# A change to a kernel

A Trainium2 kernel in Tile. Each change is traced through the code before it is run; then its result is given, and at the end why.

## The inputs

From the reference program:

~~~python
D_MODEL = 1024
BATCH = 1
SEQ = 512
DEPTH = 2
N_MIXERS = 2
N_GLA = (DEPTH + 1) // 2
N_NSA = DEPTH // 2
NORM_EPS = 1e-6
ROPE_THETA = 10000.0
NEG = -1e30
BIG = 1e9
GLA_HEADS = 4
GLA_DK = D_MODEL // 2 // GLA_HEADS
GLA_DV = D_MODEL // GLA_HEADS
GLA_QK = GLA_HEADS * GLA_DK
GLA_V = GLA_HEADS * GLA_DV
GLA_GATE_RANK = 16
GLA_GATE_NORMALIZER = 16.0
GLA_CHUNK = 64
GLA_IN = 2 * GLA_QK + GLA_V + GLA_GATE_RANK + GLA_V
NSA_HEADS = 16
NSA_GROUPS = 4
NSA_HPG = NSA_HEADS // NSA_GROUPS
NSA_DH = D_MODEL // NSA_HEADS
NSA_Q = NSA_HEADS * NSA_DH
NSA_KV = NSA_GROUPS * NSA_DH
CMP_BLOCK = 32
CMP_STRIDE = 16
CMP_HIDDEN = 256
SEL_BLOCK = 64
SEL_TOP = 16
WINDOW = 512
Q_BLOCK = 64
NSA_IN = NSA_Q + 6 * NSA_KV + 3 * NSA_HEADS + NSA_Q
DEPTH_2 = 1
N_HEADS = 16
HEAD_DIM = D_MODEL // N_HEADS
D_ATTN = N_HEADS * HEAD_DIM
BLOCK_Q = 128
SB_SCALE = HEAD_DIM ** -0.5
POOL_WINDOWS = (2, 4, 8, 16)
N_POOL_GROUPS = len(POOL_WINDOWS)
D_POOL = D_MODEL
IN_COLS = sum(SPLITS)
def setup_inputs(seed=0):
    out = dict(first_inputs(seed))
    for name, value in second_inputs(seed + 1).items():
        if name != "x":
            out[name + "_2"] = value
    return out
def setup_inputs(seed=0):
    import zlib
    import numpy as np
    out = dict(_drawn_inputs(seed))
    spreads = {}
    factors = {'gla_b_gk': 7.328,
     'nsa_b_gate': 8.0,
     'nsa_pe_k': 8.0,
     'nsa_pe_v': 2.81,
     'norm_gain_2': 8.0,
     'b_ada_2': 8.0,
     'pool_scale_2': 8.0}
    for name, (base, spread) in spreads.items():
        noise = np.random.default_rng([zlib.crc32(name.encode()), seed]).standard_normal(out[name].shape)
        drawn = base * np.exp(spread * noise) if base else spread * noise
        out[name] = __import__('jax').numpy.asarray(drawn.astype(out[name].dtype))
    for name, factor in factors.items():
        out[name] = (out[name] * factor).astype(out[name].dtype)
    return out
~~~

## The kernel

This version passes the check below. Parts that the changes do not touch are left out, as marked.

~~~python
import math
from contextlib import ExitStack
import numpy as np
import concourse.bass as bass
import concourse.tile as tile
from concourse import mybir
from concourse.masks import make_identity
from concourse._compat import with_exitstack
F32 = mybir.dt.float32
F32R = mybir.dt.float32r
BF16 = mybir.dt.bfloat16
I32 = mybir.dt.int32
# ... lines 13 to 15 left out
P = 128
T = 512
D = 1024
KC = D // P
NB = T // P
# ... lines 21 to 37 left out
def sb_steps(at=(2, 2, 2, 4)):
    seq = [("w", 0, 0)]
    for g in range(4):
        for n, step in enumerate((None, ("w", g, 1), ("pv", g, 0), ("w", g + 1, 0), ("pv", g, 1))):
            if step and step[1] < 4:
                seq.append(step)
            for pos, (kind, gg) in zip(at, (("q", g + 1), ("k", g + 1), ("v", g + 1), ("za", g))):
                if pos == n and gg < 4 and (kind, gg) != ("v", 1):
                    seq.append((kind, gg))
# ... lines 47 to 52 stand in the diff
_n = 0
for _name, _w in (("pre0", 8), ("post0", 8), ("pre1", 8), ("post1", 8), ("gain2", 8), ("pscale", 8),
                  ("fgain", 8), ("bada", 24), ("bgk", 4), ("hnorm", 2), ("inv", 1)):
# ... lines 56 to 59 left out
def tile_kernel(ctx, tc, xT, pos, vecs, w_gla, w_glr, w_gk, w_gla_out, w_nsa, w_tok, w_nsa_out, b_gate,
                pe_k, pe_v, ck1, cv1, ck2, cv2, cvec, w_ada, w_in2, pool_w, w_ba, w_bb, w_o2, out, dbg=None):
    nc = tc.nc
    V, S, G, TE = nc.vector, nc.scalar, nc.gpsimd, nc.tensor
    cp = ctx.enter_context(tc.tile_pool(name="consts", bufs=1))
    wp = ctx.enter_context(tc.tile_pool(name="weights", bufs=2))
    dp = ctx.enter_context(tc.tile_pool(name="dram", bufs=1, space=bass.MemoryType.DRAM))
    ps = ctx.enter_context(tc.tile_pool(name="psum", bufs=2, space=bass.MemoryType.PSUM))
    def f32(ap):
        return ap.bitcast(F32)
# ... lines 70 to 72 left out
        if dbg is not None and name in dbg:
# ... lines 74 to 78 left out
    def load_x(c, t0):
        nc.sync.dma_start(x[:, c:c + 2, t0:t0 + 256], xT[:, c:c + 2, t0:t0 + 256])
    def vc(name, i=0):
        o = VEC[name][0] + i
        return vec[:, o:o + 1]
    ones = cp.tile([P, P], F32, name="ones")
    V.memset(ones, 1.0)
    ident = cp.tile([P, P], F32, name="ident")
    make_identity(nc, ident)
    ident_b = cp.tile([P, P], BF16, name="ident_b")
    V.tensor_copy(ident_b, ident)
    neg = cp.tile([P, P], BF16, name="neg")
    negs = cp.tile([P, P], BF16, name="negs")
    for t_, base in ((neg, 0), (negs, -1)):
        G.memset(t_, 0.0)
        G.affine_select(t_, t_, pattern=[[-1, P]], compare_op=ALU.is_ge, fill=NEG, base=base,
                        channel_multiplier=1)
# ... lines 96 to 99 left out
    def load_unit(src, u, n=256, pool=None):
        hi = (pool or wp).tile([P, KC, n], F32R, tag="wh", name="w_hi")
        lo = (pool or wp).tile([P, KC, n], F32R, tag="wl", name="w_lo")
        h = n // 2
        for j in range(2):
            raw = wp.tile([P, KC, h], F32, tag="wr", name="w_raw", bufs=2)
            nc.sync.dma_start(raw, src[2 * u + j])
            s = slice(j * h, j * h + h)
            S.copy(hi[:, :, s], raw)
# ... lines 109 to 119 stand in the diff
    for o_, w_ in ((28, w_bb), (24, w_ba)):
# ... lines 121 to 140 stand in the diff
        wh, wl = unit
        s = slice(j * P, j * P + m)
        ts = slice(t0, t0 + tn)
        for k in range(KC):
# ... lines 145 to 148 left out
        wh, wl = unit
# ... lines 150 to 155 left out
        ts = slice(t0, t0 + tn)
# ... lines 157 to 174 left out
        V.tensor_scalar(t.bitcast(I32), v.bitcast(I32), 1, None, op0=ALU.logical_shift_right)
        V.tensor_scalar(y.bitcast(I32), t.bitcast(I32), -1, 0x5F3759DF, op0=ALU.mult, op1=ALU.add)
        V.tensor_scalar(h, v, -0.5, None, op0=ALU.mult)
        for _ in range(3):
# ... lines 179 to 182 left out
    class Squares:
# ... lines 184 to 187 left out
        def add(self, c, src, **kw):
            if c == 0:
                S.activation(self.acc, src, AF.Square, **kw)
                return
            q = npl.tile([P, 256], F32, tag="sq" + self.tag, name="sq", bufs=2)
# ... lines 193 to 206 stand in the diff
            TE.matmul(r[:, b * P:(b + 1) * P], ones, d, start=True, stop=True)
        return r[:, :256]
    def split_h(c, ts, tmp):
        S.copy(hH[:, c, ts], tmp)
# ... lines 211 to 215 left out
    rT = cp.tile([P, T], F32, name="rT")
# ... lines 217 to 220 left out
    def reload(pool, src, c, ts):
        r = pool.tile([P, 2, 256], F32, tag="xr", name="xr", bufs=2)
        nc.sync.dma_start(r, src[:, c:c + 2, ts])
        return r
    def boundary(wsrc, gain, xsrc, gain2, mods=None, keep=None):
        for t0 in HALVES:
# ... lines 227 to 237 stand in the diff
                    sq.add(m, p[:, :256])
                    S.activation(x[:, m, ts], p[:, :256], AF.Copy, scale=vc(gain, m))
            def post(t0, sq):
                ts = slice(t0, t0 + 256)
# ... lines 242 to 284 left out
    def rope_tables(after):
        with tc.tile_pool(name="rope", bufs=1) as rp:
# ... lines 287 to 333 left out
    with tc.tile_pool(name="gla", bufs=1) as gp:
        w_hi = wp.tile([P, KC, 272], F32R, tag="wh", name="w_hi")
# ... lines 336 to 353 stand in the diff
        wgk = gp.tile([16, 512], F32, name="wgk")
        nc.sync.dma_start(wgk, w_gk)
        keep = gp.tile([P, 8, 64], F32, name="keep")
        G.memset(keep, 1.0)
        G.memset(keep[:, :, 0:1], 0.0)
        glrT = gp.tile([16, T], F32, name="glrT")
        GV = [gp.tile([P, NB, 256], F32, tag="gv", name="gv", bufs=2) for h in range(2)]
        uvs.append(unit(w_gla, 4))
        for c in range(0, KC, 2):
# ... lines 363 to 369 stand in the diff
                V.tensor_scalar(gv[:, tb], pv[:, :256], rc[:, tb:tb + 1], None, op0=ALU.mult)
# ... lines 371 to 377 stand in the diff
            ts = slice(t0, t0 + 256)
            if t0:
                sq = Squares("x")
                for c in range(KC):
                    scaled_split(c, ts, vc("pre0", c))
                for c in range(KC):
                    sq.add(c, x[:, c, ts])
            gla_v(0, uvs[0], GV[0], (t0 // P, t0 // P + 1), lambda: row_scales(t0, sq))
# ... lines 386 to 392 stand in the diff
            S.activation(e1, e1, AF.Exp, scale=-1.0)
            S.activation(e1, e1, AF.Ln, bias=1.0)
            ls = gp.tile([P, T], F32, tag="ls", name="ls", bufs=2)
            V.tensor_scalar(ls, pu, vc("bgk", h), 0.0, op0=ALU.add, op1=ALU.min)
            V.tensor_sub(ls, ls, e1)
# ... lines 398 to 403 left out
        def gla_q(h, uq):
            b = B[h]
# ... lines 406 to 412 stand in the diff
                                   op1=ALU.mult)
            dec = gp.tile([P, NB, 2], F32, tag="dec", name="dec", bufs=2)
            S.activation(dec.rearrange("p a b -> p (a b)"), b[:, :, 63], AF.Exp, scale=1.0 / 16)
            qi = gp.tile([P, NB, 2, 64], F32, tag="qi", name="qi", bufs=2)
            G.tensor_copy(qi[:, :, 0], qe[:, :, 0])
# ... lines 418 to 421 left out
        def gla_k(h, uk, dec):
            b = B[h]
            ex2 = gp.tile([P, T], F32, tag="ex", name="ex2", bufs=2)
            S.activation(ex2, b.rearrange("p c i -> p (c i)"), AF.Exp, scale=-1.0 / 16)
            G.tensor_mul(ex2, ex2, rT)
            ex3 = gp.tile([P, 8, 64], F32, tag="ex3", name="ex3", bufs=2)
            V.tensor_sub(ex3, b[:, :, 63:64].to_broadcast([P, 8, 64]), b)
# ... lines 429 to 435 stand in the diff
            kb = gp.tile([P, NB, 2, 64], F32, tag="kb", name="kb", bufs=2)
            V.tensor_mul(ke.rearrange("p a b i -> p (a b i)"), pk, ex2)
            V.tensor_mul(kd.rearrange("p a b i -> p (a b i)"), pk, ex3f)
            G.tensor_copy(kb[:, :, 1], kd[:, :, 1])
            V.tensor_mul(kb[:, :, 0], kd[:, :, 0], dec[:, :, 1:2].to_broadcast([P, NB, 64]))
            return ke, kd, kb
# ... lines 442 to 448 stand in the diff
            qe, qi, dec, db = HQ[h]
            ke, kd, kb = HK[h]
            St = gp.tile([P, 256], F32, tag="St", name="St", bufs=2)
# ... lines 452 to 458 stand in the diff
                aT = gp.tile([P, P], F32, tag="aT", name="aT", bufs=2)
                G.memset(aT[64:128, 0:64], 0.0)
                V.tensor_copy(aT[0:64], pa[0:64, 0:128])
# ... lines 462 to 468 stand in the diff
                scr = gp.tile([P, 256], F32, tag="scr", name="scr", bufs=2)
# ... lines 470 to 480 stand in the diff
                        V.tensor_copy(Sn, pst[:, :256])
                    else:
                        V.scalar_tensor_tensor(Sn, St, db[:, a:a + 1], pst[:, :256], op0=ALU.mult, op1=ALU.add)
                    St = Sn
            V.tensor_scalar(ss, ss, 1.0 / 256, EPS, op0=ALU.mult, op1=ALU.add)
            y = rsqrt(ss[:], NB)
            for a in range(NB):
                G.tensor_scalar(on[:, a], on[:, a], y[:, a:a + 1], 0.0, op0=ALU.mult, op1=ALU.add)
            ON[h] = on
        def gla_gate(h):
            on = ON[h]
# ... lines 492 to 498 stand in the diff
                V.scalar_tensor_tensor(gz[:, c], pt, vc("hnorm", j), gz[:, c], op0=ALU.mult, op1=ALU.mult)
        adas = ExitStack()
        steps = ada_steps(adas.enter_context(tc.tile_pool(name="ada", bufs=1)), gz[:, 3, T - 1:T])
        def ada(n):
            for _ in range(n):
                next(steps, None)
        HQ, HK = {}, {}
# ... lines 506 to 541 left out
    with tc.tile_pool(name="nsa", bufs=1) as gp:
# ... lines 543 to 546 left out
        G.affine_select(cmask, cmask, pattern=[[P, NB], [-16, 32]], compare_op=ALU.is_ge, fill=NEG, base=-31,
                        channel_multiplier=1)
        rv = gp.tile([P, 1], F32, name="rv")
        G.memset(rv, 1.0)
        G.affine_select(rv, rv, pattern=[[0, 1]], compare_op=ALU.is_ge, fill=0.0, base=-31, channel_multiplier=1)
# ... lines 552 to 555 left out
        G.memset(vcm, 0.0)
        gates = gp.tile([P, NB, 48], F32, name="gates")
        og = x
# ... lines 559 to 565 stand in the diff
                rest()
            for i, (_, tb, p, _) in enumerate(jobs):
                u = i // 2
                nv = 280 if u == 0 else 232
                V.tensor_scalar(vv[:, tb, u * 280:u * 280 + nv], p[:, :nv], rc[:, tb:tb + 1], None, op0=ALU.mult)
# ... lines 571 to 577 left out
        def rope(p1, p2):
# ... lines 579 to 583 left out
            V.tensor_mul(tm2, p1, sinT)
            V.tensor_mul(tm, p2, sinT)
            V.tensor_mul(r2, p2, cosT)
            V.tensor_sub(r1, r1, tm)
# ... lines 588 to 602 stand in the diff
            def load_w1(src, m):
                t_ = xp.tile([P, 16, P], F32, tag="cw1", name="cw1", bufs=2)
                nc.sync.dma_start(t_, src[m])
                return t_
            w1k = [load_w1(ck1, m) for m in range(2)]
            STK = []
            for which, ped in enumerate((pe_k, pe_v)):
                st = xp.tile([P, 4, T], F32, tag="cst", name="cst", bufs=2)
                if which == 0:
                    r1, r2 = rope_unit(4)
                    for g in range(4):
                        for i, t_ in enumerate((r1, r2)):
                            nc.sync.dma_start(st[32 * i:32 * i + 32, g], t_[32 * g:32 * g + 32])
# ... lines 616 to 622 stand in the diff
                pe = xp.tile([P, 16], F32, tag="pe", name="pe", bufs=2)
                nc.sync.dma_start(pe, ped)
                stv = st[:, :, 0:496].rearrange("p g (c i) -> p g c i", i=16)
                for g in range(4):
                    S.copy(st[64:128, g, 0:496], st[0:64, g, 16:512])
                    V.tensor_add(stv[:, g], stv[:, g], pe[:, None, :].to_broadcast([P, 31, 16]))
                STK.append(stv)
            def compress(which, w1s, w2d):
                stv = STK[which]
                hid = xp.tile([P, 2, 4, 32], F32, tag="hid", name="hid", bufs=2)
# ... lines 633 to 639 stand in the diff
                    S.activation(hid[:, m, :, 0:31], ph[:, :124].rearrange("p (g c) -> p g c", g=4), AF.Silu)
# ... lines 641 to 654 stand in the diff
                                          stop=(m == 1), tile_position=(0, 32 * i))
                        for i in range(4):
                            s = slice(32 * i, 32 * i + 32)
                            V.tensor_copy(vcm[s, g, i], pg[s, :64])
            compress(0, w1k, ck2)
            compress(1, [load_w1(cv1, m) for m in range(2)], cv2)
        for br in range(2):
            r1, r2 = rope_unit(5 + br)
            for g in range(4):
                t_ = stack(r1, r2, g)
                S.copy(K2[0:64, g, br], t_)
                V.tensor_sub(K2[64:128, g, br], t_, f32(K2[0:64, g, br]))
        with tc.tile_pool(name="nsa_at", bufs=1) as tp:
            OFF = [0, 128, 384, 768]
            QS = {}
            def nsa_q(g):
                r1, r2 = rope_unit(g)
                Q, Qf = [], []
# ... lines 673 to 685 stand in the diff
                sc = tp.tile([P, T], F32, tag="cmp", name="csc", bufs=3)
                S.copy(sc, pc)
# ... lines 688 to 694 stand in the diff
                for qb in range(NB):
                    V.tensor_add(Pc[:, qb], pt[:, qb * P:(qb + 1) * P].rearrange("p (i c) -> p i c", i=4),
                                 cmask[:, qb:qb + 1].to_broadcast([P, 4, 32]))
                Pcf = Pc.rearrange("p a i c -> p (a i) c")
                st1 = tp.tile([P, 16], F32, tag="st1", name="st1")
# ... lines 700 to 702 left out
                st2 = tp.tile([P, NB, 4], F32, tag="st2", name="st2")
                st2f = st2.rearrange("p a i -> p (a i)")
                V.tensor_reduce(st2f, Pcf, axis=AX.X, op=ALU.add)
                V.reciprocal(st2f, st2f)
                V.tensor_mul(st2, st2, gates[:, :, 12 * g:12 * g + 12].rearrange("p a (i b) -> p a i b",
# ... lines 708 to 714 stand in the diff
                S.copy(PcT, pt2)
                return PcT
# ... lines 717 to 731 stand in the diff
                        TE.matmul(pp[:, :, n - P:n], ident_b, neg[:, None, :].to_broadcast([P, 2, P]),
                                  start=False, stop=True)
                        parts = [(pp[:, b], b) for b in range(2)]
                        V.tensor_reduce(nmx[:, qb], pp, axis=AX.X, op=ALU.max, negate=True)
# ... lines 736 to 742 stand in the diff
                            V.tensor_reduce(nmx[:, qb, b:b + 1], p[:, :n], axis=AX.X, op=ALU.max, negate=True)
                            parts.append((p[:, :n], b))
# ... lines 745 to 768 stand in the diff
                            V.tensor_copy(ph[:, :n], pt[:, :n])
                        ops.append(ph)
                    for b in range(2):
                        o = 64 * b
                        vs = slice(b * 256 + g * 64, b * 256 + g * 64 + 64)
# ... lines 774 to 782 left out
                t1 = tp.tile([64, T], F32, tag="t1", name="t1", bufs=1)
                S.copy(t1, pv[64:128, :])
                V.tensor_add(x[o:o + 64, c], t1, pv[0:64, :])
            def nsa_z(g):
# ... lines 787 to 793 stand in the diff
                    S.activation(zz, zz, AF.Silu)
                    V.tensor_mul(x[:, c], x[:, c], zz)
            PB, PC = {}, {}
# ... lines 797 to 812 left out
    with tc.tile_pool(name="sb_qk", bufs=1) as qp, tc.tile_pool(name="sb_v", bufs=2) as vp, ExitStack() as later:
        gp = None
        zero = vp.tile([P, 1], F32, name="zero", bufs=1)
        G.memset(zero, 0.0)
        OFF = [0, 128, 384, 768]
        TQ, TK, SV = {}, {}, {}
        def sb_v(g, uv, tbs):
# ... lines 820 to 831 stand in the diff
                if i // 2 not in SV:
                    SV[i // 2] = vp.tile([P, NB, 256], F32, tag="SV", name="SV", bufs=2)
                V.tensor_copy(SV[i // 2][:, tb], p[:, :256])
# ... lines 835 to 847 stand in the diff
                    S.copy(q[64:128, ts], f32(q[0:64, ts]))
# ... lines 849 to 860 stand in the diff
        done = set()
# ... lines 862 to 868 stand in the diff
                if (g, j) in done:
                    V.tensor_mul(zt, p, zt)
                    V.tensor_mul(x[:, c], x[:, c], zt)
# ... lines 872 to 910 stand in the diff
                        V.tensor_copy(ph[:, :n], pt[:, :n])
                    ops[i] = ph
# ... lines 913 to 916 left out
            c = 2 * g + pr
            done.add((g, pr))
            if g in done:
                V.tensor_mul(x[:, c], pv, x[:, c])
# ... lines 921 to 938 stand in the diff
                sb_v(g, unit(w_in2, 8 + g), range(NB))
            else:
                {"q": sb_q, "k": sb_k, "za": sb_za}[kind](g, unit(w_in2, base[kind] + g))
        dump("sb_og", x[:])
    with tc.tile_pool(name="br", bufs=1) as gp:
# ... lines 944 to 948 left out
        G.iota(icnt, pattern=[[1, 16]], base=1, channel_multiplier=0, allow_small_or_imprecise_dtypes=True)
        V.reciprocal(icnt, icnt)
        DD, PW = {}, {}
        def pool_diff(g):
            win = WINDOWS[g]
            uu = unit(w_in2, 16 + g)
            pw = gp.tile([P, 2, 256], F32, tag="zt", name="pw", bufs=4)
            nc.sync.dma_start(pw, pool_w[:, g])
# ... lines 957 to 963 stand in the diff
                cur = u0
                sh = 1
                while sh < win:
                    nx = gp.tile([P, T], F32, tag="us", name="us", bufs=3)
# ... lines 968 to 971 left out
                d = gp.tile([P, T], F32, tag="us", name="ud", bufs=3)
# ... lines 973 to 983 left out
        def pool_out(g):
            dH, dL, pwh, pwl = DD[g]
# ... lines 986 to 997 stand in the diff
                    TE.matmul(pm, pwh[:, k, js], dL[:, k], start=False, stop=False)
                    TE.matmul(pm, pwl[:, k, js], dH[:, k], start=False, stop=(k == 1))
                V.scalar_tensor_tensor(zt, pm, vc("pscale", c), zt, op0=ALU.mult, op1=ALU.mult)
                S.copy(pH[:, c], zt)
# ... lines 1002 to 1007 left out
        for c in range(KC):
            S.copy(aH[:, c], x[:, c])
            V.tensor_sub(aL[:, c], x[:, c], f32(aH[:, c]))
        def merge(src_m, src_w, oH, oL, add):
            for i in range(4):
# ... lines 1013 to 1019 stand in the diff
                    sgs.append(sg)
# ... lines 1021 to 1027 stand in the diff
                        V.tensor_add(x[:, m], x[:, m], sg)
                    else:
                        V.tensor_mul(x[:, m], p2, sg)
# ... lines 1031 to 1035 left out
    with tc.tile_pool(name="wout", bufs=2) as pool:
        us = [unit(w_o2, u) for u in range(2)] + [load_unit(w_o2, u, pool=pool) for u in (2, 3)]
        for t0 in HALVES:
            ts = slice(t0, t0 + 256)
            sq = Squares("o")
# ... lines 1041 to 1054 stand in the diff
    w = np.asarray(w)
    k, m = w.shape
# ... lines 1057 to 1059 left out
def layout(inp):
# ... lines 1061 to 1079 left out
    us = [rot(w[:, 256 * j:256 * j + 256]) for j in range(4)]
# ... lines 1081 to 1101 left out
def kernel(**inputs):
# ... lines 1103 to 1107 left out
    for name in ARGS:
        arrays[f"in_{name}_dram"] = a[name]
        args.append(nc.dram_tensor(f"in_{name}_dram", a[name].shape, mybir.dt.from_np(a[name].dtype),
                                   kind="ExternalInput").ap())
    args.append(nc.dram_tensor("out_0_dram", (P, KC, T), F32, kind="ExternalOutput").ap())
# ... lines 1113 to 1117 left out
~~~

## The check

Each version is built for the chip and then run in the instruction-level simulator with its race detector on. The run must end, and the outputs must be finite and agree with the reference within bounds. A version can fail by a data race, a semaphore race, a deadlock, NaN or inf, wrong values, a read of memory that it has not written, or a refusal by the build. The simulator fills memory that was never written with NaN and refuses most reads of bytes that still belong to an earlier tile. Tile gives a tile its slot at its first write; tiles of one tag take their slots in the order in which the code first writes them, while other ready work may be reordered; a deadlock over slots is found when the kernel is built. The race detector takes semaphore waits and drains, with what follows from them, as order. Queue order serves between TensorE's matmuls and transposes, except in the row-tile case below; on another engine it does not order a compute instruction's write after an earlier compute instruction's read, whatever the distance. It also counts as data races, when nothing orders them, two engines on one PSUM bank and 32-partition quadrant, reads included; two matmuls from different row tiles of one tiling mode into one bank and quadrant; and two Pool instructions in which different Q7 cores both read or both write the same 16 partitions, the cores being counted from each operand's start partition. A wait on an engine's compute instruction covers its earlier compute instructions. Most reads of SBUF or PSUM bytes last written under another tensor's name are refused, padding included.

## Change 1, to the kernel above

~~~diff
--- before.py
+++ after.py
@@ -47,6 +47,12 @@
     return seq
 BND = ((0, 1), (1, 3))
 ADA = (2, 2, 2, 2, 2, 2)
+DEPTH = 1
+PB_ = {"pj": 2, "sc": 3, "tr": 2, "pv": 1}
+BF = {"sg": 3, "be": 2, "sf": 2, "SW": 4, "PTs": 4, "SQ": 6, "SK": 6, "PTn": 3, "PB": 4, "e1": 2, "Q2": 4, "stk": 4}
+KST = 4
+WLP = 0
+FP = ()
 NSA_STEPS = nsa_steps(1, 6)
 SB_STEPS = sb_steps((0, 1, 2, 3))
 VEC = {}
@@ -109,11 +115,11 @@
             V.tensor_sub(lo[:, :, s], raw, f32(hi[:, :, s]))
         return hi, lo
     ORDER = [(w_gla, u) for u in (4, 7, 8, 0, 2, 5, 6, 1, 3, 9, 10)]
-    ORDER += [(w_gla_out, 0), (w_gla_out, 1), (w_tok, 0), (w_tok, 1)]
+    ORDER += [(w_gla_out, 0), (w_gla_out, 1), None, (w_tok, 0), (w_tok, 1)]
     ORDER += [(w_nsa, u) for u in (4, 7, 5, 6)]
     ORDER += [(w_nsa, st_[1] + (8 if st_[0] == "z" else 0)) for st_ in NSA_STEPS if st_[0] in ("q", "z")]
-    ORDER += [(w_nsa_out, 0), (w_nsa_out, 1)]
-    ORDER += [(w_in2, 8), (w_in2, 9)]
+    ORDER += [(w_nsa_out, 0), (w_nsa_out, 1), None]
+    ORDER += [(w_in2, 8), (w_in2, 9), None]
     base = {"q": 0, "k": 4, "v": 8, "za": 12}
     ORDER += [(w_in2, base[st_[0]] + st_[1]) for st_ in SB_STEPS if st_[0] in base]
     ORDER += [(w_in2, u) for u in (16, 17, 20, 18, 21, 19, 22, 23)]
@@ -121,20 +127,20 @@
         for u in range(4):
             ORDER += [(w_in2, o_ + u), (w_, u)]
     ORDER += [(w_o2, 0), (w_o2, 1)]
-    order = iter(ORDER)
     ahead = []
-    def prefetch():
-        o_ = next(order, None)
-        if o_ is not None:
+    def prefetch(depth=1):
+        while len(ahead) < depth and ORDER and ORDER[0]:
+            o_ = ORDER.pop(0)
             ahead.append((o_, load_unit(*o_, n=280 if o_[0] is w_tok else 256)))
-    def unit(src, u, more=True):
-        if not ahead:
-            prefetch()
+    def unit(src, u):
+        prefetch()
         o_, t_ = ahead.pop(0)
         assert o_[0] is src and o_[1] == u
-        if more:
-            prefetch()
+        prefetch(DEPTH)
         return t_
+    def go_on():
+        ORDER.pop(0)
+        prefetch()
     def psum(tag="pj", bufs=2):
         return ps.tile([P, 512], F32, tag=tag, name="ps_" + tag, bufs=bufs)
     def proj_feat(unit, j, p, aH, aL, m=P, t0=0, tn=T):
@@ -193,14 +199,14 @@
             S.activation(q, src, AF.Square, **kw)
             (G if c in self.pool_adds else V).tensor_add(self.acc, self.acc, q)
         def rstd(self):
-            p = psum("tr")
+            p = psum("tr", PB_["tr"])
             for b in range(2):
                 TE.matmul(p[:, b:b + 1], self.acc[:, b * P:(b + 1) * P], ones[:, 0:1], start=True, stop=True)
             v = npl.tile([P, 2], F32, tag="rsv", name="rsv", bufs=2)
             V.tensor_scalar(v, p[:, 0:2], 1.0 / D, EPS, op0=ALU.mult, op1=ALU.add)
             return rsqrt(v, 2)
     def spread(y):
-        r = psum("tr")
+        r = psum("tr", PB_["tr"])
         for b in range(2):
             d = npl.tile([P, P], F32, tag="rsd", name="rsd", bufs=2)
             V.tensor_scalar(d, ident, y[:, b:b + 1], None, op0=ALU.mult)
@@ -227,11 +233,11 @@
             for c in range(KC):
                 split_h(c, slice(t0, t0 + 256), x[:, c, t0:t0 + 256])
         with tc.tile_pool(name="wout", bufs=2) as pool:
-            us = [unit(wsrc, u, more=(u == 0)) for u in range(2)] + [load_unit(wsrc, u, pool=pool) for u in (2, 3)]
-            prefetch()
+            us = [unit(wsrc, u) for u in range(2)] + [load_unit(wsrc, u, pool=pool) for u in (2, 3)]
+            go_on()
             def out(t0, sq, m0):
                 ts = slice(t0, t0 + 256)
-                jobs = [(us[m // 2], m % 2, psum("sc", 3) if m0 % 4 else psum()) for m in range(m0, m0 + 2)]
+                jobs = [(us[m // 2], m % 2, psum("sc", PB_["sc"]) if m0 % 4 else psum("pj", PB_["pj"])) for m in range(m0, m0 + 2)]
                 proj_feats(jobs, hH, hL, t0, 256)
                 for m in range(m0, m0 + 2):
                     p = jobs[m - m0][2]
@@ -336,18 +342,18 @@
         w_lo = wp.tile([P, KC, 272], F32R, tag="wl", name="w_lo")
         raws = [wp.tile([P, KC, 136], F32, tag="wr", name="w_raw", bufs=2) for _ in range(2)]
         sq = Squares("x")
-        for k in (0, 4):
-            load_x(k, 0)
+        for k in range(0, KC, KST):
+            for c in range(k, k + KST, 2):
+                load_x(c, 0)
             for j in range(2):
-                nc.sync.dma_start(raws[j][:, k:k + 4], w_glr[j][:, k:k + 4])
-                if j == 0:
-                    load_x(k + 2, 0)
-            for c in range(k, k + 4):
+                nc.sync.dma_start(raws[j][:, k:k + KST], w_glr[j][:, k:k + KST])
+            for c in range(k, k + KST):
                 scaled_split(c, slice(0, 256), vc("pre0", c))
             for j in range(2):
                 s = slice(j * 136, j * 136 + 136)
-                S.copy(w_hi[:, k:k + 4, s], raws[j][:, k:k + 4])
-                V.tensor_sub(w_lo[:, k:k + 4, s], raws[j][:, k:k + 4], f32(w_hi[:, k:k + 4, s]))
+                S.copy(w_hi[:, k:k + KST, s], raws[j][:, k:k + KST])
+                (G if WLP else V).tensor_sub(w_lo[:, k:k + KST, s], raws[j][:, k:k + KST],
+                                             f32(w_hi[:, k:k + KST, s]))
         for c in range(KC):
             sq.add(c, x[:, c, 0:256])
         uvs = [(w_hi, w_lo)]
@@ -363,7 +369,7 @@
             load_x(c, 256)
         def gla_v(h, uv, gv, tbs, then=lambda: None):
             n = 272 if h == 0 else 256
-            jobs = [(uv, tb, psum("sc", 3) if h % 2 else psum(), n) for tb in tbs]
+            jobs = [(uv, tb, psum("sc", PB_["sc"]) if h % 2 else psum("pj", PB_["pj"]), n) for tb in tbs]
             proj_toks(jobs, hH, hL)
             then()
             for _, tb, pv, _ in jobs:
@@ -371,7 +377,7 @@
                 if h == 0:
                     gl = gp.tile([P, 16], F32, tag="gl", name="gl", bufs=2)
                     V.tensor_scalar(gl, pv[:, 256:272], rc[:, tb:tb + 1], None, op0=ALU.mult)
-                    pt = psum("pv", 1)
+                    pt = psum("pv", PB_["pv"])
                     TE.transpose(pt[:16, :P], gl, ident)
                     S.copy(glrT[:, tb * P:(tb + 1) * P], pt[:16, :P])
         for t0 in HALVES:
@@ -386,7 +392,7 @@
             gla_v(1, uvs[1], GV[1], (t0 // P, t0 // P + 1))
         B = {}
         for h in range(4):
-            pu = psum()
+            pu = psum("pj", PB_["pj"])
             TE.matmul(pu, wgk[:, h * P:(h + 1) * P], glrT, start=True, stop=True)
             e1 = gp.tile([P, T], F32, tag="e1", name="e1", bufs=2)
             S.activation(e1, pu, AF.Abs, bias=vc("bgk", h))
@@ -406,7 +412,7 @@
             ex = gp.tile([P, T], F32, tag="ex", name="ex", bufs=2)
             S.activation(ex, b.rearrange("p c i -> p (c i)"), AF.Exp, scale=1.0 / 16)
             G.tensor_mul(ex, ex, rT)
-            pq = psum()
+            pq = psum("pj", PB_["pj"])
             proj_feat(uq, h % 2, pq, hH, hL)
             qe = gp.tile([P, NB, 2, 64], F32, tag="qe", name="qe", bufs=2)
             V.scalar_tensor_tensor(qe.rearrange("p a b i -> p (a b i)"), pq, float(P) ** -0.5, ex, op0=ALU.mult,
@@ -429,7 +435,7 @@
             ex3f = ex3.rearrange("p c i -> p (c i)")
             S.activation(ex3f, ex3f, AF.Exp, scale=1.0 / 16)
             G.tensor_mul(ex3f, ex3f, rT)
-            pk = psum()
+            pk = psum("pj", PB_["pj"])
             proj_feat(uk, h % 2, pk, hH, hL)
             ke = gp.tile([P, NB, 2, 64], F32, tag="ke", name="ke", bufs=2)
             kd = gp.tile([P, NB, 2, 64], F32, tag="kd", name="kd", bufs=2)
@@ -442,7 +448,7 @@
         def gla_z(h):
             uz = unit(w_gla, 7 + h)
             for j in range(2):
-                pz = psum()
+                pz = psum("pj", PB_["pj"])
                 proj_feat(uz, j, pz, hH, hL)
                 V.tensor_mul(gz[:, 2 * h + j], pz, rT)
         def gla_core(h, gv):
@@ -452,7 +458,7 @@
             on = gp.tile([P, NB, 256], F32, tag="on", name="on", bufs=4)
             ss = gp.tile([P, NB], F32, tag="ss", name="ss", bufs=2)
             for a in range(NB):
-                pa = psum("sc", 3)
+                pa = psum("sc", PB_["sc"])
                 TE.matmul(pa[0:64, 0:64], ke[:, a, 0], qe[:, a, 0], start=True, stop=True)
                 TE.matmul(pa[0:64, 64:128], kd[:, a, 0], qe[:, a, 1], start=True, stop=True)
                 TE.matmul(pa[64:128, 64:128], ke[:, a, 1], qe[:, a, 1], start=True, stop=True)
@@ -462,7 +468,7 @@
                 V.tensor_copy(aT[64:128, 64:128], pa[64:128, 64:128])
                 G.affine_select(aT, aT, pattern=[[1, P]], compare_op=ALU.is_ge, fill=0.0, base=0,
                                 channel_multiplier=-1)
-                po = psum("pv", 1)
+                po = psum("pv", PB_["pv"])
                 TE.matmul(po[:, :256], aT, gv[:, a], start=True, stop=(a == 0))
                 if a > 0:
                     TE.matmul(po[:, :256], qi[:, a].rearrange("p b i -> p (b i)"), St, start=False, stop=True)
@@ -470,11 +476,11 @@
                 S.activation(scr, po[:, :256], AF.Square, accum_out=ss[:, a:a + 1])
                 V.tensor_copy(on[:, a], po[:, :256])
                 if a < NB - 1:
-                    pt = psum("tr", 2)
+                    pt = psum("tr", PB_["tr"])
                     TE.transpose(pt[:, :P], kb[:, a].rearrange("p b i -> p (b i)"), ident)
                     kt = gp.tile([P, P], F32, tag="kt", name="kt", bufs=2)
                     S.copy(kt, pt[:, :P])
-                    pst = psum("sc", 3)
+                    pst = psum("sc", PB_["sc"])
                     TE.matmul(pst[:, :256], kt, gv[:, a], start=True, stop=True)
                     Sn = gp.tile([P, 256], F32, tag="St", name="St", bufs=2)
                     if a == 0:
@@ -492,7 +498,7 @@
             zz = gz[:, 2 * h:2 * h + 2].rearrange("p a t -> p (a t)")
             S.activation(zz, zz, AF.Silu)
             for j in range(2):
-                pt = psum("tr", 2)
+                pt = psum("tr", PB_["tr"])
                 for a in range(NB):
                     TE.transpose(pt[:, a * P:(a + 1) * P], on[:, a, j * P:(j + 1) * P], ident)
                 c = 2 * h + j
@@ -559,7 +565,7 @@
         uts = [unit(w_tok, u) for u in range(2)]
         for t0 in HALVES:
             tbs = (t0 // P, t0 // P + 1)
-            jobs = [(uts[u], tb, psum("sc", 3) if u else psum(), 280) for u in range(2) for tb in tbs]
+            jobs = [(uts[u], tb, psum("sc", PB_["sc"]) if u else psum("pj", PB_["pj"]), 280) for u in range(2) for tb in tbs]
             for js in (jobs,) if t0 else (jobs[:2], jobs[2:]):
                 proj_toks(js, hH, hL)
             if t0:
@@ -588,15 +594,15 @@
             V.tensor_add(r2, r2, tm2)
             return r1, r2
         def stack(r1, r2, i):
-            t_ = gp.tile([64, T], F32, tag="stk", name="stk", bufs=4)
+            t_ = gp.tile([64, T], F32, tag="stk", name="stk", bufs=BF["stk"])
             for n, r in enumerate((r1, r2)):
                 nc.sync.dma_start(t_[32 * n:32 * n + 32], r[32 * i:32 * i + 32])
             return t_
         def rope_unit(i):
             u = unit(w_nsa, i)
-            p1 = psum()
+            p1 = psum("pj", PB_["pj"])
             proj_feat(u, 0, p1, hH, hL)
-            p2 = psum()
+            p2 = psum("pj", PB_["pj"])
             proj_feat(u, 1, p2, hH, hL)
             return rope(p1, p2)
         with tc.tile_pool(name="cmp", bufs=1) as xp:
@@ -616,7 +622,7 @@
                 else:
                     u = unit(w_nsa, 7)
                     for j in range(2):
-                        p = psum()
+                        p = psum("pj", PB_["pj"])
                         proj_feat(u, j, p, hH, hL)
                         for e in range(2):
                             V.tensor_mul(st[0:64, 2 * j + e], p[64 * e:64 * e + 64], rT[64 * e:64 * e + 64])
@@ -633,7 +639,7 @@
                 G.memset(hid, 0.0)
                 for m in range(2):
                     w1 = w1s[m]
-                    ph = psum("sc", 3)
+                    ph = psum("sc", PB_["sc"])
                     for i in range(16):
                         TE.matmul(ph[:, :124], w1[:, i], stv[:, :, :, i], start=(i == 0),
                                   stop=(i == 15))
@@ -641,14 +647,14 @@
                 w2 = xp.tile([P, 2, 64], F32, tag="cw2", name="cw2", bufs=2)
                 nc.sync.dma_start(w2, w2d)
                 if which == 0:
-                    pc = psum("sc", 3)
+                    pc = psum("sc", PB_["sc"])
                     for m in range(2):
                         TE.matmul(pc[:64, :P], w2[:, m], hid[:, m].rearrange("p g c -> p (g c)"), start=(m == 0),
                                   stop=(m == 1))
                     S.activation(kcm.rearrange("p g c -> p (g c)"), pc[:64, :P], AF.Copy, scale=0.125)
                 else:
                     for g in range(4):
-                        pg = psum("sc", 3)
+                        pg = psum("sc", PB_["sc"])
                         for i in range(4):
                             for m in range(2):
                                 TE.matmul(pg[32 * i:32 * i + 32, :64], hid[:, m, g], w2[:, m], start=(m == 0),
@@ -673,13 +679,13 @@
                 for i in range(4):
                     t_ = stack(r1, r2, i)
                     Qf.append(t_)
-                    q = tp.tile([P, T], F32R, tag="Q2", name="Q2", bufs=4)
-                    qs = tp.tile([64, T], F32R, tag="Q2s", name="Q2s", bufs=4)
+                    q = tp.tile([P, T], F32R, tag="Q2", name="Q2", bufs=BF["Q2"])
+                    qs = tp.tile([64, T], F32R, tag="Q2s", name="Q2s", bufs=BF["Q2"])
                     S.activation(q[0:64], t_, AF.Copy, scale=0.125)
                     V.tensor_copy(q[64:128], f32(q[0:64]))
                     V.scalar_tensor_tensor(qs, t_, 0.125, f32(q[0:64]), op0=ALU.mult, op1=ALU.subtract)
                     Q.append((q, qs))
-                pc = psum("sc", 3)
+                pc = psum("sc", PB_["sc"])
                 for i in range(4):
                     TE.matmul(pc[32 * i:32 * i + 32, :], kcm[:, g], Qf[i], start=True, stop=True,
                               tile_position=(0, 32 * i))
@@ -688,7 +694,7 @@
                 QS[g] = Q, sc
             def nsa_cmp(g):
                 sc = QS[g][1]
-                pt = psum("tr", 2)
+                pt = psum("tr", PB_["tr"])
                 for qb in range(NB):
                     TE.transpose(pt[:, qb * P:(qb + 1) * P], sc[:, qb * P:(qb + 1) * P], ident)
                 Pc = tp.tile([P, NB, 4, 32], F32, tag="cmp", name="Pc", bufs=3)
@@ -708,7 +714,7 @@
                                                                                   b=3)[:, :, :, 0])
                 V.tensor_scalar(st2[:, 0], st2[:, 0], rv, None, op0=ALU.mult)
                 V.tensor_mul(Pcf, Pcf, st2f[:, :, None].to_broadcast([P, 16, 32]))
-                pt2 = psum("tr", 2)
+                pt2 = psum("tr", PB_["tr"])
                 for qb in range(NB):
                     TE.transpose(pt2[:, qb * P:(qb + 1) * P], Pc[:, qb].rearrange("p i c -> p (i c)"), ident)
                 PcT = tp.tile([P, T], F32, tag="cmp", name="PcT", bufs=3)
@@ -717,15 +723,14 @@
             def nsa_p(g, i):
                 h = 4 * g + i
                 q, qs = QS[g][0][i]
-                pbs = [tp.tile([P, 1280], F32, tag="PB", name="PB", bufs=4) for _ in range(2)]
+                pbs = [tp.tile([P, 1280], F32, tag="PB", name="PB", bufs=BF["PB"]) for _ in range(2)]
                 sm = tp.tile([P, NB, 2], F32, tag="sm", name="sm", bufs=4)
-                V.memset(sm, 0.0)
                 nmx = tp.tile([P, NB, 2], F32, tag="nmx", name="nmx", bufs=4)
                 for qb in range(NB):
                     n = P * (qb + 1)
                     s = slice(qb * P, (qb + 1) * P)
                     if qb < 2:
-                        p = psum("sc", 3)
+                        p = psum("sc", PB_["sc"])
                         pp = p[:, :2 * n].rearrange("p (b n) -> p b n", b=2)
                         TE.matmul(pp, q[:, s], K2[:, g, :, 0:n], start=True, stop=False)
                         TE.matmul(pp, qs[:, s], K2[0:64, g, :, 0:n], start=False, stop=False)
@@ -736,7 +741,7 @@
                     else:
                         parts = []
                         for b in range(2):
-                            p = psum("sc", 3)
+                            p = psum("sc", PB_["sc"])
                             TE.matmul(p[:, :n], q[:, s], K2[:, g, b, 0:n], start=True, stop=False)
                             TE.matmul(p[:, :n], qs[:, s], K2[0:64, g, b, 0:n], start=False, stop=False)
                             TE.matmul(p[:, n - P:n], ident_b, neg, start=False, stop=True)
@@ -745,24 +750,25 @@
                     for pp_, b in parts:
                         S.activation(pbs[b][:, OFF[qb]:OFF[qb] + n], pp_, AF.Exp, bias=nmx[:, qb, b:b + 1],
                                      accum_out=sm[:, qb, b:b + 1])
-                    V.reciprocal(sm[:, qb], sm[:, qb])
-                    V.tensor_mul(sm[:, qb], sm[:, qb], gates[:, qb, 3 * h + 1:3 * h + 3])
+                V.reciprocal(sm, sm)
+                V.tensor_mul(sm, sm, gates[:, :, 3 * h + 1:3 * h + 3])
+                for qb in range(NB):
                     for b in range(2):
-                        o = slice(OFF[qb], OFF[qb] + n)
+                        o = slice(OFF[qb], OFF[qb] + P * (qb + 1))
                         G.tensor_scalar(pbs[b][:, o], pbs[b][:, o], sm[:, qb, b:b + 1], 0.0, op0=ALU.mult,
                                         op1=ALU.add)
                 return pbs
             def nsa_pv(g, i, pbs, PcT):
-                pv = psum("pv", 1)
+                pv = psum("pv", PB_["pv"])
                 for kb in range(NB):
                     n = T - kb * P
                     ops = []
                     for b in range(2):
-                        pt = psum("tr", 2)
+                        pt = psum("tr", PB_["tr"])
                         for qb in range(kb, NB):
                             TE.transpose(pt[:, (qb - kb) * P:(qb - kb + 1) * P],
                                          pbs[b][:, OFF[qb] + kb * P:OFF[qb] + (kb + 1) * P], ident)
-                        ph = tp.tile([P, T], F32, tag="PT", name="PT", bufs=3)
+                        ph = tp.tile([P, T], F32, tag="PT", name="PT", bufs=BF["PTn"])
                         if b:
                             S.copy(ph[:, :n], pt[:, :n])
                         else:
@@ -787,7 +793,7 @@
                 u = unit(w_nsa, 8 + g)
                 for j in range(2):
                     c = 2 * g + j
-                    p = psum()
+                    p = psum("pj", PB_["pj"])
                     proj_feat(u, j, p, hH, hL)
                     zz = tp.tile([P, T], F32, tag="cmp", name="zz", bufs=3)
                     V.tensor_mul(zz, p, rT)
@@ -820,12 +826,12 @@
             if g not in SV:
                 SV[g] = vp.tile([P, NB, 256], F32, tag="SV", name="SV", bufs=2)
             for tb in tbs:
-                p = psum()
+                p = psum("pj", PB_["pj"])
                 proj_tok(uv, tb, p, 256, hH, hL)
                 V.tensor_copy(SV[g][:, tb], p[:, :256])
         def sb_vs(uvs, t0):
             tbs = (t0 // P, t0 // P + 1)
-            jobs = [(uvs[g], tb, psum("sc", 3) if g else psum(), 256) for g in range(2) for tb in tbs]
+            jobs = [(uvs[g], tb, psum("sc", PB_["sc"]) if g else psum("pj", PB_["pj"]), 256) for g in range(2) for tb in tbs]
             for js in (jobs,) if t0 else (jobs[:2], jobs[2:]):
                 proj_toks(js, hH, hL)
             for i, (_, tb, p, _) in enumerate(jobs):
@@ -835,13 +841,13 @@
         def sb_q(g, u, t0=0, tn=T):
             ts = slice(t0, t0 + tn)
             for j in range(2):
-                p = psum()
+                p = psum("pj", PB_["pj"])
                 proj_feat(u, j, p, hH, hL, t0=t0, tn=tn)
                 for e in range(2):
                     pe_ = p[64 * e:64 * e + 64, :tn]
                     if t0 == 0:
-                        TQ[g, 2 * j + e] = (qp.tile([P, T], F32R, tag="SQ", name="SQ", bufs=6),
-                                            qp.tile([64, T], F32R, tag="SQs", name="SQs", bufs=6))
+                        TQ[g, 2 * j + e] = (qp.tile([P, T], F32R, tag="SQ", name="SQ", bufs=BF["SQ"]),
+                                            qp.tile([64, T], F32R, tag="SQs", name="SQs", bufs=BF["SQ"]))
                     q, qs = TQ[g, 2 * j + e]
                     S.activation(q[0:64, ts], pe_, AF.Copy, scale=0.125)
                     V.scalar_tensor_tensor(qs[:, ts], pe_, 0.125, f32(q[0:64, ts]), op0=ALU.mult, op1=ALU.subtract)
@@ -849,12 +855,12 @@
         def sb_k(g, u, t0=0, tn=T):
             ts = slice(t0, t0 + tn)
             for j in range(2):
-                p = psum()
+                p = psum("pj", PB_["pj"])
                 proj_feat(u, j, p, hH, hL, t0=t0, tn=tn)
                 for e in range(2):
                     pe_ = p[64 * e:64 * e + 64, :tn]
                     if t0 == 0:
-                        TK[g, 2 * j + e] = qp.tile([P, T], F32R, tag="SK", name="SK", bufs=6)
+                        TK[g, 2 * j + e] = qp.tile([P, T], F32R, tag="SK", name="SK", bufs=BF["SK"])
                     k_ = TK[g, 2 * j + e]
                     S.copy(k_[0:64, ts], pe_)
                     V.tensor_sub(k_[64:128, ts], pe_, f32(k_[0:64, ts]))
@@ -862,7 +868,7 @@
         def sb_za(g, u):
             for j in range(2):
                 c = 2 * g + j
-                p = psum()
+                p = psum("pj", PB_["pj"])
                 proj_feat(u, j, p, hH, hL)
                 zt = gp.tile([P, T], F32, tag="zt", name="zt", bufs=2)
                 S.activation(zt, p, AF.Sigmoid)
@@ -872,39 +878,44 @@
                 else:
                     V.tensor_mul(x[:, c], p, zt)
             done.add(g)
-        def sb_w(g, i):
-            q, qs = TQ[g, i]
-            k_ = TK[g, i]
-            w = gp.tile([P, 1280], F32, tag="SW", name="SW", bufs=4)
+        def sb_w(g, pr):
+            w = gp.tile([P, 2, 1280], F32, tag="SW", name="SW", bufs=2)
             for qb in range(NB):
                 n = P * (qb + 1)
                 s = slice(qb * P, (qb + 1) * P)
-                p = psum("sc", 3)
-                TE.matmul(p[:, :n], q[:, s], k_[:, 0:n], start=True, stop=False)
-                TE.matmul(p[:, :n], qs[:, s], k_[0:64, 0:n], start=False, stop=False)
-                TE.matmul(p[:, n - P:n], ident_b, negs, start=False, stop=True)
-                sg = gp.tile([P, T], F32, tag="sg", name="sg", bufs=2)
-                be = gp.tile([P, T], F32, tag="be", name="be", bufs=2)
-                S.activation(be[:, :n], p[:, :n], AF.Sigmoid, scale=-1.0)
-                S.activation(sg[:, :n], p[:, :n], AF.Sigmoid)
-                sf = gp.tile([P, T + 1], F32, tag="sf", name="sf", bufs=2)
-                G.memset(sf[:, n:n + 1], 1.0)
-                V.tensor_tensor_scan(sf[:, 0:n][:, ::-1], be[:, 0:n][:, ::-1], zero[:, 0:1].to_broadcast([P, n]), 1.0,
-                                     ALU.mult, ALU.add)
-                G.tensor_mul(w[:, OFF[qb]:OFF[qb] + n], sg[:, :n], sf[:, 1:n + 1])
+                for es in ((0, 1),) if qb < 2 else ((0,), (1,)):
+                    m = len(es)
+                    p = psum("sc", PB_["sc"])[:, :m * n].rearrange("p (e n) -> p e n", e=m)
+                    for j, e in enumerate(es):
+                        (q, qs), k_ = TQ[g, 2 * pr + e], TK[g, 2 * pr + e]
+                        TE.matmul(p[:, j], q[:, s], k_[:, 0:n], start=True, stop=False)
+                        TE.matmul(p[:, j], qs[:, s], k_[0:64, 0:n], start=False, stop=False)
+                        TE.matmul(p[:, j, n - P:n], ident_b, negs, start=False, stop=True)
+                    sg = gp.tile([P, T], F32, tag="sg", name="sg",
+                                 bufs=BF["sg"])[:, :m * n].rearrange("p (e n) -> p e n", e=m)
+                    be = gp.tile([P, T], F32, tag="be", name="be",
+                                 bufs=BF["be"])[:, :m * n].rearrange("p (e n) -> p e n", e=m)
+                    S.activation(be, p, AF.Sigmoid, scale=-1.0)
+                    S.activation(sg, p, AF.Sigmoid)
+                    sf = SF.pop(0)
+                    SF.append(sf)
+                    for j in range(m):
+                        V.tensor_tensor_scan(sf[:, j, T - n:T][:, ::-1], be[:, j][:, ::-1],
+                                             zero[:, 0:1].to_broadcast([P, n]), 1.0, ALU.mult, ALU.add)
+                    G.tensor_mul(w[:, es[0]:es[-1] + 1, OFF[qb]:OFF[qb] + n], sg, sf[:, 0:m, T - n + 1:T + 1])
             return w
         def sb_pv(g, pr, W):
             pair = (2 * pr, 2 * pr + 1)
-            pv = psum("pv", 1)
+            pv = psum("pv", PB_["pv"])
             for kb in range(NB):
                 n = T - kb * P
                 ops = {}
                 for i in pair:
-                    pt = psum("tr", 2)
+                    pt = psum("tr", PB_["tr"])
                     for qb in range(kb, NB):
                         TE.transpose(pt[:, (qb - kb) * P:(qb - kb + 1) * P],
-                                     W[i][:, OFF[qb] + kb * P:OFF[qb] + (kb + 1) * P], ident)
-                    ph = gp.tile([P, T], F32, tag="PT", name="PT", bufs=4)
+                                     W[:, i % 2, OFF[qb] + kb * P:OFF[qb] + (kb + 1) * P], ident)
+                    ph = gp.tile([P, T], F32, tag="PT", name="PT", bufs=BF["PTs"])
                     if i % 2:
                         S.copy(ph[:, :n], pt[:, :n])
                     else:
@@ -921,18 +932,21 @@
             else:
                 V.tensor_copy(x[:, c], pv)
         W = {}
-        uvs = [unit(w_in2, 8 + g, more=(g == 0)) for g in range(2)]
+        uvs = [unit(w_in2, 8 + g) for g in range(2)]
         with tc.tile_pool(name="sb_first", bufs=2) as fp:
             uq, uk = load_unit(w_in2, 0, pool=fp), load_unit(w_in2, 4, pool=fp)
-            prefetch()
+            go_on()
             for t0 in HALVES:
                 sb_vs(uvs, t0)
                 sb_q(0, uq, t0, 256)
                 sb_k(0, uk, t0, 256)
         gp = later.enter_context(tc.tile_pool(name="sb", bufs=1))
+        SF = [gp.tile([P, 2, T + 1], F32, name="SF%d" % i) for i in range(2)]
+        for sf in SF:
+            G.memset(sf[:, :, T:T + 1], 1.0)
         for kind, g, *pr in SB_STEPS:
             if kind == "w":
-                W[g, pr[0]] = {i: sb_w(g, i) for i in (2 * pr[0], 2 * pr[0] + 1)}
+                W[g, pr[0]] = sb_w(g, pr[0])
             elif kind == "pv":
                 sb_pv(g, pr[0], W[g, pr[0]])
             elif kind == "v":
@@ -957,7 +971,7 @@
             dH = gp.tile([P, 2, T], F32R, tag="dH", name="dH", bufs=2)
             dL = gp.tile([P, 2, T], F32R, tag="dL", name="dL", bufs=2)
             for j in range(2):
-                p = psum()
+                p = psum("pj", PB_["pj"])
                 proj_feat(uu, j, p, hH, hL)
                 u0 = gp.tile([P, T], F32, tag="zt", name="u0", bufs=4)
                 V.tensor_copy(u0, p)
@@ -986,12 +1000,12 @@
             uz = unit(w_in2, 20 + g)
             for j in range(2):
                 c = 2 * g + j
-                p = psum()
+                p = psum("pj", PB_["pj"])
                 proj_feat(uz, j, p, hH, hL)
                 zt = gp.tile([P, T], F32, tag="zt", name="zt", bufs=4)
                 S.activation(zt, p, AF.Sigmoid)
                 V.tensor_mul(zt, p, zt)
-                pm = psum("sc", 3)
+                pm = psum("sc", PB_["sc"])
                 js = slice(j * P, (j + 1) * P)
                 for k in range(2):
                     TE.matmul(pm, pwh[:, k, js], dH[:, k], start=(k == 0), stop=False)
@@ -1013,7 +1027,7 @@
                 um = unit(w_in2, src_m + i)
                 sgs = []
                 for j in range(2):
-                    p = psum()
+                    p = psum("pj", PB_["pj"])
                     proj_feat(um, j, p, hH, hL)
                     sg = gp.tile([P, T], F32, tag="zt", name="sgm", bufs=4)
                     S.activation(sg, p, AF.Sigmoid)
@@ -1021,7 +1035,7 @@
                 uw = unit(src_w, i)
                 for j in range(2):
                     m, sg = 2 * i + j, sgs[j]
-                    p2 = psum("sc", 3)
+                    p2 = psum("sc", PB_["sc"])
                     proj_feat(uw, j, p2, oH, oL)
                     if add:
                         V.tensor_mul(sg, p2, sg)
@@ -1041,14 +1055,20 @@
             for m in range(KC):
                 if m % 2 == 0:
                     xo = reload(pool, x2d, m, ts)
-                p = psum()
+                p = psum("pj", PB_["pj"])
                 proj_feat(us[m // 2], m % 2, p, hH, hL, t0=t0, tn=256)
                 V.scalar_tensor_tensor(x[:, m, ts], p[:, :256], mod[:, 16 + m:17 + m], xo[:, m % 2], op0=ALU.mult,
                                        op1=ALU.add)
                 sq.add(m, x[:, m, ts])
             r = spread(sq.rstd())
+            if FP:
+                S.copy(rT[:, ts], r)
             for c in range(KC):
-                V.scalar_tensor_tensor(x[:, c, ts], x[:, c, ts], vc("fgain", c), r, op0=ALU.mult, op1=ALU.mult)
+                if c in FP:
+                    G.scalar_tensor_tensor(x[:, c, ts], x[:, c, ts], vc("fgain", c), rT[:, ts], op0=ALU.mult,
+                                           op1=ALU.mult)
+                else:
+                    V.scalar_tensor_tensor(x[:, c, ts], x[:, c, ts], vc("fgain", c), r, op0=ALU.mult, op1=ALU.mult)
                 if c % 2 == 1:
                     nc.sync.dma_start(out[:, c - 1:c + 1, ts], x[:, c - 1:c + 1, ts])
 def _units(w, n=P):
~~~

### Trace

1. Hunks in the diff's order.
- Module constants: `DEPTH`, `PB_`, `BF`, `KST`, `WLP`, `FP`.
- Weight queue: `ORDER` becomes a consumed list with three `None` marks; `prefetch`, `unit`, `go_on` change; tags wh, wl, wr.
- `psum()` calls take counts from `PB_`.
- `boundary`: `more=` and `prefetch()` become `go_on()`.
- First load: DMA order of x and `raws`, step `KST`.
- NSA: bufs of stk, Q2, PB, PT from `BF`; `nsa_p` drops the memset of `sm` and makes one reciprocal and one product.
- SB: `sb_w` takes a pair of heads; `SW` becomes `[P, 2, 1280]` with 2 slots; sg has 3; sf becomes two lasting tiles `SF0`, `SF1`; `sb_pv` indexes `W[:, i % 2, ...]`.
- Tail: branches on `FP`.

2. Constants. PSUM: pj 2 + sc 3 + tr 2 + pv 1 = 8 banks, equal to the old arguments (`psum()` was pj with 2). `BF` gives stk 4, Q2 4, PB 4, PTn 3, PTs 4, SQ 6, SK 6, be 2, all as before; sg goes from 2 to 3. The BF keys e1, sf, SW are not read by the printed lines. `FP = ()` makes `if FP` and `c in FP` false; `WLP = 0` keeps V.

3. Does the queue deliver the units in the asserted order? `unit(w_gla, 4)`: `ahead` is empty, unit 4 loads and is popped, then `prefetch(DEPTH)` loads unit 7. One unit stays ahead, so the first `prefetch()` of the next call does nothing. After `(w_gla, 10)` the head is `(w_gla_out, 0)`. In `boundary`, `unit(...,0)` loads 1; `unit(...,1)` pops it and meets `ORDER[0] is None`, so nothing loads. Units 2 and 3 go into their own pool, then `go_on()` removes the mark and loads `(w_tok, 0)`. That is the old `more=(u == 0)` plus `prefetch()`. The second mark follows `(w_nsa_out, 1)`; `go_on` loads `(w_in2, 8)`. The third follows `(w_in2, 9)`, with `go_on()` after the `sb_first` loads. At the end `ORDER` is empty and `while ... and ORDER` stops. The slot order of wh, wl, wr is unchanged, so no new slot cycle arises. Left-out lines might call these helpers; the printed uses are consistent.

4. First load. k = 0: `load_x(0, 0)`, `load_x(2, 0)` bring chunks 0 to 3; `raws[j][:, 0:4]` for both j; then `scaled_split` on 0..3. k = 4 repeats for 4..7. Every byte read by `S.copy` and `tensor_sub` has its DMA above it. Only the DMA order differs.

5. Is `sm` read unwritten, or does `accum_out` add onto old contents, with the memset gone? Each (qb, b) gets `accum_out=sm[:, qb, b:b + 1]`: qb 0 and 1 through `parts` from `enumerate`-like pairs b = 0, 1; qb 2 and 3 through the loop on b. That makes 8 of 8 columns before `V.reciprocal(sm, sm)`. As to accumulation, `gla_core` uses `ss` with `accum_out=ss[:, a:a + 1]` and no memset between its `gp.tile` and that line; an adding form would read memory that it has not written there and fail the check, so the output overwrites. The suspicion closes on that line.

6. Product: `gates[:, :, 3 * h + 1:3 * h + 3]` is [P, 4, 2], equal to `sm`. The Pool scaling uses `P * (qb + 1)` in place of the stale `n`: widths 128, 256, 384, 512, ending at 768 + 512 = 1280. Pool reads `sm` after the V product, a dependency that Tile makes a wait for. The next `nsa_p` takes another of 4 `sm` slots.

7. `sb_w` in PSUM. qb = 0: es = (0, 1), m·n = 256; qb = 1: 512 columns, exactly 2 KiB; qb = 2: 384, one head per bank; qb = 3: 512. In a shared bank, head 1's `start=True` comes after head 0's `stop=True`. The Trainium skill's PSUM page says that `first_mm` clears the bits over the bank and not the data. Head 0 does not add again, so its sums stay. Inside a head, the third matmul writes `n - P:n`, whose bits the first one set. ScalarE reads both heads only after all six matmuls, since the tile's dependencies cover them; both readers of the bank are on ScalarE. The K = 64 matmul beside K = 128 ones is the same mix as before, both starting at row 0.

8. Scan indices. For n = 128, the reversed scan writes `sf[:, j, 384:512]`; position 384 + k holds be[k]·…·be[127]. Pool reads `385:513`, so element k gets the product from k + 1, and k = 127 gets column 512 = 1.0. The old form was `sf[:, 1:n + 1]` with a 1 at n: identical. For n = 512 the write is 0:512 and the read 1:513. With m = 1, `sf[:, 0:1]` matches sg [P, 1, n], and `w[:, es[0]:es[-1] + 1]` selects head 0 or 1, one plane. Shapes agree in all cases.

9. Who writes column T? `G.memset(sf[:, :, T:T + 1], 1.0)` runs on both planes before the step loop. The scans end at T, so the ones survive every reuse. Can the third use of `SF0` overwrite data that Pool still reads? Queue order would not order V's write after G's read, but the tile is one named tile, so the recorded write-after-read makes a semaphore wait. The rotation `pop(0)`/`append` asks for no new slot; it keeps both tiles live, each in the slot that its memset took. The two tiles have different names and no tag; each then needs its own slot. Were they to share one slot of a `bufs=1` pool, the build would find a cycle; the names SF0 and SF1 speak against this.

10. `SW` slots: steps run w(0,0), w(0,1), pv(0,0), w(1,0), pv(0,1), w(1,1), and so on. At w(1,0) the slot of w(0,0) has had its last read in pv(0,0), printed earlier. Never more than two are live. `W[:, i % 2, ...]` with i = 2pr, 2pr + 1 picks planes 0, 1, matching e. Transposes for kb ≤ qb read inside the n columns written. The uses of ops in four left-out lines do not touch the new layout visibly.

11. SQ and SK with 6 slots: q(1) comes after w(0,0), which now reads TQ[0,0] and TQ[0,1] together; its third and fourth tiles reuse these two. w(0,1) uses tiles 2 and 3, not overwritten. k(1) comes after w(0,1). No cycle.

12. Space in the SB phase: sf 2·2052 = 4104 B becomes 2·4104 = 8208 B; sg adds 2048 B; growth is 6152 B. SW is 20480 B either way. Printed SB tiles: SQ, SQs, SK 36864; SV 8192; SW 20480; sg 6144; be 4096; SF 8208; PT 8192; zt 4096, about 94 KiB. The NSA phase carries K2 (4·2·512 words, 16 KiB by its indices), stk 8, Q2 and Q2s 16, PB 20, cmp 6, PT 6, vv about 8, rope tables and temporaries more, close to the same size and accepted before. Weights (44800 B) and x, hH, hL, rT (50 KiB) bring SB to about 188 KiB before the small constants and the `npl` tiles, under 208 KiB. The total is not fully printed, but the margin is larger than the growth.

13. Operand legality: Pool's new multiply has only SBUF operands; Sigmoid reads PSUM and writes SBUF; the scan remains 2-D per head. No Pool operand in the new lines leaves partition 0 as its start.

14. Weighing: no fault was met. The riskiest new access is Pool's read of `sf[:, 0:m, T - n + 1:T + 1]`, closed by the memset of column T and the scan into `T - n:T`. Remaining doubt lies in the unprinted space total and the default tag of the SF tiles. The forecast is a pass.

Verdict before the run: it passes the check (chance of passing: 88 in 100).

### Result

The version passed the check.

## Why change 1 passed

A near version deadlocked:

~~~text
DeadlockException: Deadlock detected!
Tile SF_7461 (needed by I-7463, InstMemset from kernel.py::946) is waiting for a slot of tag 'SF' (without tag= or offset=, a tile's tag is its name) of pool 'sb' (bufs=1); all of that tag's slots are held by SF_7460.
Tile be_7518 (needed by I-7519, InstActivation from kernel.py::898) is waiting for a slot of tag 'be' (without tag= or offset=, a tile's tag is its name) of pool 'sb' (bufs=2); all of that tag's slots are held by be_7487, be_7508.
Tile ps_sc_7628 (needed by I-7629, InstMatmult from kernel.py::891) is waiting for a slot of tag 'sc' of pool 'psum' (bufs=3); all of that tag's slots are held by ps_sc_7513, ps_sc_7523, ps_sc_7614.
[cut]
~~~

From that version to this one:

~~~diff
--- before.py
+++ after.py
@@ -942,5 +942,5 @@
                 sb_k(0, uk, t0, 256)
         gp = later.enter_context(tc.tile_pool(name="sb", bufs=1))
-        SF = [gp.tile([P, 2, T + 1], F32, name="SF") for _ in range(2)]
+        SF = [gp.tile([P, 2, T + 1], F32, name="SF%d" % i) for i in range(2)]
         for sf in SF:
             G.memset(sf[:, :, T:T + 1], 1.0)
~~~

The place most easily broken is the pair of lasting tiles in pool `sb`, opened with `bufs=1`. In that pool a tile's tag is its name unless `tag=` is given (the message states this), and tiles of one tag share `bufs` slots. Here `name="SF%d" % i` gives the tags `SF0` and `SF1`, one slot each, so both can stay live through the step loop.

In the near version both tiles were named `SF`. `G.memset(sf[:, :, T:T + 1], 1.0)` gave the first its slot. Its last use lies far later, because `SF.pop(0)` and `SF.append(sf)` bring it back on every second pass. The second tile's memset needs a slot before that. The message says so: `SF_7461`, needed by `I-7463`, an InstMemset, waits while `SF_7460` holds all slots. The `be` and `sc` waits likely follow from it, since the scans into the second tile cannot run and `be` and PSUM slots fill.

Column T also holds: both planes are set to 1.0 once, the scans write only `T - n:T`, and the read is `T - n + 1:T + 1`. The removed memset of `sm` is safe because all 8 columns are written by `accum_out` before `V.reciprocal(sm, sm)`.

On a chip. No chip run of this version is shown, and a pass in the simulator leaves that open.

The trace in hindsight. The forecast was right. Step 9 decided it: it noted the different names without a tag, and said that sharing one slot of a `bufs=1` pool would make the build find a cycle, which the near run shows. The 4104 to 8208 B for the scan tiles, the growth of 6152 B and the 96272 B (about 94 KiB) of printed SB tiles all hold. Step 14 named Pool's read as the riskiest access and left the default tag as a doubt; the message settles that doubt, and the pass settles the space total. Step 5 inferred that `accum_out` overwrites from `ss` in `gla_core`, sound as code evidence. Step 12 rested partly on unprinted tiles, step 10 on four left-out lines.

To carry over. When a rotating buffer is replaced by several tiles that stay live together in a pool with `bufs=1` and are given no `bufs=` of their own, check that each has its own name or tag, since tiles made under one name then share that tag's single slot and the second one's first write waits for the first one's last use.
